# A change to a kernel

A Trainium2 kernel in raw Bass. Each change is traced through the code before it is run; then its result is given, and at the end why.

## The inputs

From the reference program:

~~~python
D_MODEL = 1024
BATCH = 1
SEQ = 512
DEPTH = 2
DEC_BATCH = 1
DEC_SEQ = 32
PAST_LEN = 256
CHUNK = 64
Q_BLOCK = 128
EPS = 1e-6
ROPE_BASE = 10000.0
F32 = jnp.float32
N_AB = DEPTH // 2
N_CD = DEPTH // 2
RET_HEADS = 4
RET_DK = 64
RET_DV = 128
SB_HEADS = 8
SB_DH = 64
BAND_HEADS = 8
BAND_DH = 64
BAND_CHUNKS = 8
BAND_WINDOW = BAND_CHUNKS * CHUNK
REL_CLIP = 128
SSD_HEADS = 8
SSD_P = 64
SSD_GROUPS = 2
SSD_N = 128
SSD_CONV = 4
SSD_INNER = SSD_HEADS * SSD_P
SSD_CONV_DIM = SSD_INNER + 2 * SSD_GROUPS * SSD_N
D_FF = 2816
RET_QK_W = RET_HEADS * RET_DK
RET_V_W = RET_HEADS * RET_DV
SB_W = SB_HEADS * SB_DH
BAND_W = BAND_HEADS * BAND_DH
AB_IN = 2 * RET_QK_W + 2 * RET_V_W + 3 * SB_W
AB_OUT = RET_V_W + SB_W
CD_IN = 3 * BAND_W + SSD_INNER + SSD_CONV_DIM + SSD_HEADS
CD_OUT = BAND_W + SSD_INNER
kernel_name = 'hybrid_streaming_encoder_step'
~~~

The reference program's inputs, by name, type and shape:

~~~text
x_prompt: float32 [1, 512, 1024]
x_sample: float32 [1, 32, 1024]
state_ret: float32 [1, 1, 4, 64, 128]
cache_sb_k: float32 [1, 1, 256, 8, 64]
cache_sb_v: float32 [1, 1, 256, 8, 64]
cache_band_k: float32 [1, 1, 256, 8, 64]
cache_band_v: float32 [1, 1, 256, 8, 64]
state_ssm: float32 [1, 1, 8, 64, 128]
state_conv: float32 [1, 1, 3, 1024]
norm_g: float32 [2, 3, 1024]
ffn_w_in: float32 [2, 2, 1024, 5632]
ffn_w_out: float32 [2, 2, 2816, 1024]
final_g: float32 [1024]
w_in_ab: float32 [1, 1024, 3072]
ret_gain: float32 [1, 512]
w_out_ab: float32 [1, 1024, 1024]
w_in_cd: float32 [1, 1024, 3080]
rel_bias: float32 [1, 8, 257]
conv_w: float32 [1, 4, 1024]
conv_b: float32 [1, 1024]
dt_bias: float32 [1, 8]
a_log: float32 [1, 8]
d_skip: float32 [1, 8]
ssd_gain: float32 [1, 512]
w_out_cd: float32 [1, 1024, 1024]
~~~

## The kernel

This version passes the check below. Parts that the changes do not touch are left out, as marked.

~~~python
from contextlib import ExitStack
import numpy as np
import concourse.bass as bass
from concourse import mybir
ALU = mybir.AluOpType
ACT = mybir.ActivationFunctionType
AXX = mybir.AxisListType.X
F32 = mybir.dt.float32
F32R = mybir.dt.float32r
P = 128
LP, LS = 512, 32
T = LP + LS
# ... lines 13 to 26 left out
TILES = LP // P
NORMS = 7
OFF = {0: 0, 1: 512, 3: 896, 2: 1024}
LEN = {j: LP - P * j for j in range(TILES)}
ZW = 1280
# ... lines 32 to 39 left out
def tables():
    c = np.zeros((P, NCONST), np.float64)
    r = np.arange(P)
    row, col = r[:, None], r[None, :]
# ... lines 44 to 50 left out
    same = row // 64 == col // 64
# ... lines 52 to 55 left out
    for h in range(RET_H):
# ... lines 57 to 59 left out
        half = slice(64 * (h % 2), 64 * (h % 2) + 64)
        at = C_QDEC + LS * (h // 2)
# ... lines 62 to 73 left out
def trunk(nc, ins, outs, ret_cdec):
    with ExitStack() as ctx:
        at = [(nc.sbuf_base + 63) // 64 * 64]
# ... lines 77 to 107 left out
        SC = DC * 0 + 2 * T * 4
        sq_t = place("sq_t", [4, T], F32, free_at)
        sk_t = place("sk_t", [4, T], F32, free_at + 8704)
        sv_n = place("sv_n", [5, 512], F32, free_at + 17408)
# ... lines 112 to 120 left out
        att = place("att", [ZW], F32, ssum_at)
# ... lines 122 to 124 left out
        ro = place("ro", [4, T], F32, a_at)
        rsq = place("rsq", [4, T], F32, a_at + 8704)
        se = [place("se0", [ZW], F32, tab_at + 8192), place("se1", [ZW], F32, tab_at),
              place("se2", [ZW], F32, u_at), place("se3", [ZW], F32, u_at + 23552)]
        sps = [place("sps0", [2, ZW], F32R, a_at + 4 * SC + 17408), place("sps1", [2, ZW], F32R, u_at + 5120)]
        cr = place("cr", [4, P], F32R, tg_at)
        CR_NEGT, CR_NEG1, CR_ID, CR_MASK = range(4)
        bq_t = place("bq_t", [4, T], F32, free_at)
        bk_t = place("bk_t", [4, T], F32, free_at + 8704)
        bv_n = place("bv_n", [5, 512], F32, free_at + 17408)
        bc_t = place("bc_t", [4, T], F32, a_at + 2 * SC)
        dtn = place("dtn", [5, 40], F32, free_at + 27648)
        cs = place("cs", [DC, 3], F32, a_at + 4 * SC + 28480)
        cnew = place("cnew", [DC, 2, 3], F32, a_at + 4 * SC + 28576)
        cd_end = free_at + 28448
        zs = place("zs", [4, T], F32, a_at + 4 * SC)
        xs_n = place("xs_n", [5, 512], F32, a_at + 4 * SC + 8704)
        b_n = place("b_n", [5, 256], F32, a_at + 4 * SC + 18944)
        xpad = place("xpad", [2, 550], F32, a_at + 4 * SC + 24064)
        cacc = place("cacc", [547], F32, a_at)
        dtda = place("dtda", [T], F32, a_at + SC)
        dtl = place("dtl", [T], F32, a_at + SC + 2176)
        dtr = place("dtr", [T], F32, sil_at)
        hl = place("hl", [SSD_H, P], F32, ssum_at)
        cbm = place("cbm", [SSD_G, P], F32, ssum_at + 4096)
        eg = place("eg", [2, 24], F32, ssum_at + 5120)
        ea = place("ea", [1], F32, ssum_at + 6400)
        seg = place("seg", [SSD_H, P], F32, tg_at)
        xd = place("xd", [512], F32, a_at)
        xw = place("xw", [512], F32, a_at + 2048)
        yn = place("yn", [512], F32, a_at + 4096)
        yt = place("yt", [512], F32, a_at + 6144)
        sst = place("sst", [2, 512], F32, a_at + 4 * SC + 24064)
        yq = place("yq", [4, T], F32, a_at + 4 * SC + 8704)
        yout = place("yout", [DC, T], F32, a_at)
        bqz = place("bqz", [4, 2, LS], F32, sil_at)
        bst = place("bst", [2, 3, 2], F32, sil_at + 1024)
        pr = [place("pr0", [2, 512], F32, ssum_at), place("pr1", [2, 512], F32, a_at + 36352)]
        pt = place("pt", [2, 512], F32, tg_at)
        bsm = place("bsm", [2, PAST + LS], F32, u_at)
        kb_t = place("kb_t", [4, PAST], F32, u_at + 10240)
        vb_n = place("vb_n", [2, 512], F32, u_at + 14336)
        assert max(ab_end, cd_end) <= nc.sbuf_usable_end, (ab_end, cd_end, nc.sbuf_usable_end)
        ps = ctx.enter_context(nc.psum_tensor("ps", [P, 8, 512], F32))
        psf = ps[:].rearrange("p b n -> p (b n)")
        def bank(b, lo=0, hi=512, r0=0, r1=P):
            return ps[r0:r1, b, lo:hi]
        def pair(b):
            return ps[:, b:b + 2, 0:HT]
        def halves(ap):
            return ap.rearrange("p (a b) -> p a b", a=2)
        def sem(name):
            return ctx.enter_context(nc.semaphore(name))
        def C(at_, n=P, r0=0, r1=P):
            return const[r0:r1, at_:at_ + n]
        x_loaded = [sem(f"x_loaded{m}") for m in range(DC)]
        par_loaded, const_loaded, tab_loaded = sem("par_loaded"), sem("const_loaded"), sem("tab_loaded")
        cache_loaded, bt_loaded, cdc_loaded = sem("cache_loaded"), sem("bt_loaded"), sem("cdc_loaded")
        raw_loaded = [sem("raw_loaded0"), sem("raw_loaded1")]
        w_high = sem("w_high")
        w_split = [sem("w_split0"), sem("w_split1")]
        prod_done = [sem("prod_done0"), sem("prod_done1")]
        evac = [sem("evac0"), sem("evac1")]
        u_high, u_ready = sem("u_high"), sem("u_ready")
        first_loaded, ones_ready, ss_part = sem("first_loaded"), sem("ones_ready"), sem("ss_part")
        sq_done, ss_added, ss_total, rms_root, rstd_ready = (
            sem("sq_done"), sem("ss_added"), sem("ss_total"), sem("rms_root"), sem("rstd_ready"))
        sil_done, glu_done, act_high, act_ready = (
            sem("sil_done"), sem("glu_done"), sem("act_high"), sem("act_ready"))
        out_done = sem("out_done")
        y_ready = sem("y_ready")
        dve_step, act_step, pool_step = sem("dve_step"), sem("act_step"), sem("pool_step")
        conv_src, tp_done, tp_free = sem("conv_src"), sem("tp_done"), sem("tp_free")
        rot_src, rot_done, rot_free, rg_ready = sem("rot_src"), sem("rot_done"), sem("rot_free"), sem("rg_ready")
        rs_done, rs_att, ro_done, ro_evac, ro_sq, ro_ss, ro_root, ret_mix, cr_ready = (
            sem("rs_done"), sem("rs_att"), sem("ro_done"), sem("ro_evac"), sem("ro_sq"), sem("ro_ss"),
            sem("ro_root"), sem("ret_mix"), sem("cr_ready"))
        kt_done, kd_ready, st_done, st_ready = sem("kt_done"), sem("kd_ready"), sem("st_done"), sem("st_ready")
        qs_ready, skv_out = sem("qs_ready"), [sem("skv_out0"), sem("skv_out1")]
        rqk_ready, half_done, half_free = sem("rqk_ready"), sem("half_done"), sem("half_free")
        z_done, sb_ln, sb_sp, sb_high, cum_done, sb_w, so_done, so_mix = (
            sem("z_done"), sem("sb_ln"), sem("sb_sp"), sem("sb_high"), sem("cum_done"), sem("sb_w"),
            sem("so_done"), sem("so_mix"))
        conv_acc, conv_out, dt_evac, dt_ln, dt_ready, dtn_done, dtn_ready, a_neg = (
            sem("conv_acc"), sem("conv_out"), sem("dt_evac"), sem("dt_ln"), sem("dt_ready"), sem("dtn_done"),
            sem("dtn_ready"), sem("a_neg"))
        z_silu = sem("z_silu")
        g_done, g_exp, cb_done, hl_ready, seg_done, seg_exp, m_ready, xw_ready, y_done, y_sum, yt_done, yz_done = (
            sem("g_done"), sem("g_exp"), sem("cb_done"), sem("hl_ready"), sem("seg_done"), sem("seg_exp"),
            sem("m_ready"), sem("xw_ready"), sem("y_done"), sem("y_sum"), sem("yt_done"), sem("yz_done"))
        s_scaled, sst_ready, sst_loaded, yss_done, y_root, ssd_mix = (
            sem("s_scaled"), sem("sst_ready"), sem("sst_loaded"), sem("yss_done"), sem("y_root"), sem("ssd_mix"))
        bq_ready = sem("bq_ready")
        bs_done, b_max, b_exp, b_norm, bp_done, bp_copied, bo_done, band_mix, bt_masked = (
            sem("bs_done"), sem("b_max"), sem("b_exp"), sem("b_norm"), sem("bp_done"), sem("bp_copied"),
            sem("bo_done"), sem("band_mix"), sem("bt_masked"))
        y_sq, conv_left = sem("y_sq"), sem("conv_left")
        stages = []
        for f in range(2):
            stages += [(ins["wf_in"][f, 0], GC, DC), (ins["wf_out"][f, 0], DC // 2, GC),
                       (ins["wf_in"][f, 1], GC, DC), (ins["wf_out"][f, 1], DC // 2, GC)]
            if f == 0:
                stages += [(ins["w_ab"], 12, DC), (ins["w_abo"][0], DC // 2, DC // 2),
                           (ins["w_abo"][1], DC // 2, DC // 2)]
        for f in range(2, 4):
            stages += [(ins["wf_in"][f, 0], GC, DC), (ins["wf_out"][f, 0], DC // 2, GC),
                       (ins["wf_in"][f, 1], GC, DC), (ins["wf_out"][f, 1], DC // 2, GC)]
            if f == 2:
                stages += [(ins["w_bv"], 2, DC), (ins["w_dt"], 1, DC), (ins["w_cd"], 10, DC),
                           (ins["w_cdo"][0], DC // 2, DC // 2), (ins["w_cdo"][1], DC // 2, DC // 2)]
        STAGE = {}
        pairs, slot = 0, [0, 0]
        for n, (arr, count, K) in enumerate(stages):
            lone = arr is ins["w_dt"]
            STAGE[n] = (pairs, slot[0], slot[1], count, K, lone)
            pairs += count
            slot = [slot[0] + count, slot[1] + (0 if lone else count)]
        FFN_STAGE = [0, 7, 11, 20]
        AB_IN, AB_RET, AB_OUT, CD_V, CD_DT, CD_IN, CD_SSD, CD_OUT = 4, 5, 6, 15, 16, 17, 18, 19
        BAND = [(c, t) for c in range(3) for t in range(TILES)] + [(3, TILES)] + [(3, t) for t in range(TILES)]
        BAND_N = len(BAND)
        IN_AT = {0: 20, 1: 21, 2: 22, 3: 23}
        SECOND_AT = [6, 10, 15]
        FIRST_OUT = [p_ - 4 + sum(q < p_ for q in SECOND_AT) for p_ in range(BAND_N)]
# ... lines 249 to 254 stand in the diff
            if count >= 2:
                with eng.Fori(0, count // 2) as i:
                    for j in range(2):
                        body(2 * i + j, (first + j) % 2, i, j)
            if count % 2:
                body(count - 1, (first + count - 1) % 2, count // 2, 0)
        ctx.enter_context(nc.allow_non_contiguous_dma(reason="small tables"))
        block = ctx.enter_context(nc.Block())
        @block.sync
        def _(sp):
            for n, (arr, count, K) in enumerate(stages):
                first, c0, c1, _, _, lone = STAGE[n]
                width = (1 if lone else 2) * K * P
                def load(i, par_, *_):
                    sp.dma_start(wraw[:, par_, 0:width], arr[i]).then_inc(raw_loaded[par_], 16)
                def load_after(i, par_, *_):
                    sp.wait_ge(w_split[1], c1 + i - 1)
                    load(i, par_)
                if n == 0:
                    sp.dma_start(wraw[:, 0, 0:K * P], arr[0][:, 0:K * P]).then_inc(first_loaded, 16)
                    for m in range(1, DC, 2):
                        sp.dma_start(x[:, m, :], ins["x"][m]).then_inc(x_loaded[m], 16)
                    sp.dma_start(wraw[:, 0, K * P:2 * K * P], arr[0][:, K * P:2 * K * P]).then_inc(raw_loaded[0], 16)
                    sp.wait_ge(x_loaded[DC - 1], 16)
                    load(1, 1)
                    with sp.Fori(1, count // 2) as it:
                        for j in range(2):
                            load_after(2 * it + j, j)
                    load_after(count - 1, (count - 1) % 2)
                elif n == CD_IN:
                    for i in range(count):
                        if i == 1:
                            sp.wait_ge(w_split[0], c0)
                        sp.wait_ge(w_split[1], c1 + max(i - 1, 0))
                        load(i, (first + i) % 2)
                else:
                    pairs_loop(sp, n, load_after)
        @block.gpsimd
        def _(pool):
            high = ctx.enter_context(pool.register("highs"))
            pool.reg_mov(high, 0)
            for n, (arr, count, K) in enumerate(stages):
                first, c0, c1, _, _, lone = STAGE[n]
                per = 1 if lone else 2
                def split(i, par_, it, j):
                    start = n == 0 and isinstance(i, int) and i == 0
                    if not start:
                        pool.wait_ge(raw_loaded[par_], 16 * ((first + j) // 2 + 1 + it))
                    for s in range(per):
                        if start:
                            pool.wait_ge((first_loaded, raw_loaded[0])[s], 16)
                        if not isinstance(i, int) or (c0, c1)[s] + i:
                            pool.wait_ge(prod_done[s], (c0, c1)[s] + i)
                        pool.reg_add(high, high, 1)
                        raw = wraw[:, par_, s * K * P:(s + 1) * K * P]
                        nc.gpsimd.tensor_scalar(wh[:, s, 0:K * P], raw, 1.0, 1.0, ALU.mult,
                                                ALU.mult).then_inc(w_high, 1)
                        pool.wait_ge(w_high, pool.snap(high))
                        nc.gpsimd.tensor_tensor(wl[:, s, 0:K * P], raw, wh[:, s, 0:K * P].bitcast(F32),
                                                ALU.subtract).then_inc(w_split[s], 1)
                if n == 0:
                    split(0, 0, 0, 0)
                    split(1, 1, 0, 1)
                    with pool.Fori(1, count // 2) as it:
                        for j in range(2):
                            split(2 * it + j, j, it, j)
                    split(count - 1, (count - 1) % 2, count // 2, 0)
                else:
                    pairs_loop(pool, n, split)
        @block.tensor
        def _(pe):
            def product(s, c, K, act_t, ready, base, k0=0, mixes=None, b0=0):
                pe.wait_ge(w_split[s], c + 1)
                if not isinstance(c, int) or c:
                    pe.wait_ge(evac[s], c)
                for k in range(K):
                    if ready is not None:
                        pe.wait_ge(ready, mixes[k] if mixes else base + k + 1)
                    for w, parts in ((wh, (0, 1)), (wl, (0,))):
                        for part in parts:
# ... lines 335 to 340 left out
            def half_product(s, c, K, act_t, half, b):
                if half == 0:
                    pe.wait_ge(w_split[s], c + 1)
                for k in range(K):
                    for w, parts in ((wh, (0, 1)), (wl, (0,))):
                        for part in parts:
# ... lines 347 to 360 left out
            def run(stage, act_t, ready, base, lo=0, hi=None, body=None):
                _, c0, c1, count, K, _ = STAGE[stage]
                hi = count if hi is None else hi
                if hi - lo == 1:
                    product(0, c0 + lo, K, act_t, ready, base)
                    product(1, c1 + lo, K, act_t, ready, base)
# ... lines 367 to 369 left out
                with pe.Fori(lo, hi) as i:
                    product(0, c0 + i, K, act_t, ready, base)
                    product(1, c1 + i, K, act_t, ready, base)
                    if body:
                        body(i - lo)
# ... lines 375 to 379 left out
            def opening():
# ... lines 381 to 383 left out
                for k in range(K):
                    pe.wait_ge(u_ready, k + 1)
                    for w, parts in ((wh, (0, 1)), (wl, (0,))):
                        for part in parts:
# ... lines 388 to 468 left out
            def ret_scores(h):
# ... lines 470 to 473 left out
                else:
                    pe.wait_ge(rs_att, RET_SEQ[h - 1])
                pe.wait_ge(rqk_ready, 3 + c)
                for j in (0, 1, 3, 2):
                    last = nc.tensor.matmul(psf[:, OFF[j]:OFF[j] + LEN[j]],
                                            rqk[b:b + 64, 2 + c, j * P:(j + 1) * P], rqk[b:b + 64, c, j * P:LP],
                                            start=(j != 3), stop=True, skip_group_check=True)
                last.then_inc(rs_done, 1)
            def ret_scores_sample():
                pe.wait_ge(kd_ready, 4)
                pe.wait_ge(qs_ready, 1)
                for h in range(RET_H):
                    last = nc.tensor.matmul(bank(5, h * LS, (h + 1) * LS, 0, LS), rqk[:, 2 + h // 2, LP:T],
                                            qz[:, h // 2, h % 2, :], start=True, stop=True, skip_group_check=True)
                last.then_inc(rs_done, 1)
            def ret_out(h):
                pe.wait_ge(rs_att, RET_SEQ[h])
                if h == 0:
                    pe.wait_ge(evac[1], c1 + 7)
                else:
                    pe.wait_ge(ro_evac, RET_SEQ[h - 1])
                for j in range(TILES):
                    last = nc.tensor.matmul(bank(3, j * P, 512), rv_n[:, j, h * P:(h + 1) * P],
                                            att[:, OFF[j]:OFF[j] + LEN[j]], start=(j == 0), stop=(j == TILES - 1))
                last.then_inc(ro_done, 1)
            def ret_out_sample():
                pe.wait_ge(rs_att, 2)
                pe.wait_ge(cache_loaded, 16)
                pe.wait_ge(qs_ready, 1)
                for h in range(RET_H):
                    o = bank(5, P + h * LS, P + (h + 1) * LS)
                    nc.tensor.matmul(o, rv_n[0:LS, 4, h * P:(h + 1) * P], att_s[0:LS, h, :],
                                     start=True, stop=False, skip_group_check=True)
                    last = nc.tensor.matmul(o, s0[:, h // 2, :], qs[:, h // 2, h % 2, :],
                                            start=False, stop=True, skip_group_check=True)
                last.then_inc(ro_done, 1)
            def ret_sums(h):
                pe.wait_ge(ro_sq, RET_SEQ[h])
                if h == 0:
                    pe.wait_ge(kd_ready, 4)
                else:
                    pe.wait_ge(ro_root, h + 1)
                nc.tensor.matmul(bank(4), C(C_ONE), rsq[:, h, 0:LP], start=True, stop=True).then_inc(ro_ss, 1)
            def ret_sums_sample():
                pe.wait_ge(ro_sq, 2)
                nc.tensor.matmul(bank(5, 0, P), C(C_ONE), rsq[:, :, LP:T], start=True, stop=True).then_inc(ro_ss, 1)
            def ret_state():
                pe.wait_ge(ro_root, 1)
                for c in range(2):
                    for j in range(TILES):
                        for h in (2 * c, 2 * c + 1):
                            b = 64 * (h % 2)
                            nc.tensor.matmul(bank(5, c * P, (c + 1) * P, b, b + 64), kd[:, j, h * 64:(h + 1) * 64],
                                             rv_n[:, j, h * P:(h + 1) * P], start=(j == 0), stop=(j == TILES - 1),
                                             skip_group_check=True)
                for h in range(RET_H):
                    c, b = h // 2, 64 * (h % 2)
                    last = nc.tensor.matmul(bank(5, 256 + c * P, 256 + (c + 1) * P, b, b + 64),
                                            kd[0:LS, 4, h * 64:(h + 1) * 64],
                                            rv_n[0:LS, 4, h * P:(h + 1) * P], start=True, stop=True,
                                            skip_group_check=True)
                last.then_inc(st_done, 1)
            def stick_z(p_):
                h = HEADS[p_]
                B = 512 * 3 * (p_ % 2)
                if p_ == 0:
                    pe.wait_ge(rs_att, 5)
                    pe.wait_ge(evac[0], c0 + 11)
                    pe.wait_ge(cr_ready, 4)
                elif p_ == 1:
                    pe.wait_ge(ro_evac, 5)
                    pe.wait_ge(ro_root, 5)
                    pe.wait_ge(st_ready, 2)
                else:
                    pe.wait_ge(sb_w, p_ - 1)
                if p_ == 2:
                    pe.wait_ge(evac[1], c1 + 11)
                if p_ == 4:
                    pe.wait_ge(cache_loaded, 48)
                    pe.wait_ge(qs_ready, 2)
# ... lines 554 to 567 stand in the diff
                            at_ = B + 256 * kt + 2 * LS * c
                            nc.tensor.matmul(psf[:, at_:at_ + 2 * LS], kc_t[:, c, kt * P:(kt + 1) * P],
                                             sqz[:, c, :, :], start=(c == 0 and kt == 0), stop=False,
                                             skip_group_check=True)
                        at_ = B + 512 + 2 * LS * c
                        nc.tensor.matmul(psf[0:LS, at_:at_ + 2 * LS], sk_t[:, c, LP:T],
                                         sqz[:, c, :, :], start=(c == 0), stop=False,
                                         skip_group_check=True)
                    for hh in range(SB_H):
                        at_ = B + 512 + LS * hh
                        last = nc.tensor.matmul(psf[0:LS, at_:at_ + LS], C(C_ID, LS, 0, LS),
                                                C(C_MASKNEG, LS, 0, LS), start=False, stop=False,
                                                skip_group_check=True)
                last.then_inc(z_done, 1)
            def stick_cum(p_):
                h = HEADS[p_]
# ... lines 584 to 600 stand in the diff
                        n = P if kt < 2 else LS
                        o = psf[0:n, B + 256 * kt:B + 256 * (kt + 1)]
                        last = nc.tensor.matmul(o, C(C_NEGT, n, 0, n), S[0:n, 256 * kt:256 * (kt + 1)], start=False,
                                                stop=(kt == 2), skip_group_check=True)
                        for k2 in range(kt + 1, 3):
                            n2 = P if k2 < 2 else LS
                            nc.tensor.matmul(o, C(C_NEG1, n, 0, n2), S[0:n2, 256 * k2:256 * (k2 + 1)],
                                             start=False, stop=(k2 == 2), skip_group_check=True)
                last.then_inc(cum_done, 1)
            def stick_out(p_, before):
                two = (p_ - 1, p_)
                pe.wait_ge(sb_w, p_ + 1)
                if before:
# ... lines 614 to 627 stand in the diff
                pe.wait_ge(sb_w, p_ + 1)
                pe.wait_ge(so_mix, before)
                for c in range(4):
                    for kt in range(3):
                        n = P if kt < 2 else LS
                        for hh in (2 * c, 2 * c + 1):
                            b = 64 * (hh % 2)
                            v = vc_n[:, kt, hh * 64:(hh + 1) * 64] if kt < 2 else sv_n[0:LS, 4, hh * 64:(hh + 1) * 64]
                            at_ = 256 * kt + LS * hh
                            last = nc.tensor.matmul(bank(6, c * LS, (c + 1) * LS, b, b + 64), v,
                                                    W[0:n, at_:at_ + LS], start=(kt == 0), stop=(kt == 2),
                                                    skip_group_check=True)
                last.then_inc(so_done, 1)
            _, r0, r1, _, KR, _ = STAGE[AB_RET]
            def ret_product(j):
                m, half = j // 2, j % 2
                s, c = m % 2, (r0, r1)[m % 2] + m // 2
                if half:
                    pe.wait_ge(half_free, len(chunks) + m + 1)
                elif m == 0:
                    pe.wait_ge(half_free, len(chunks))
                    pe.wait_ge(ret_mix, 4)
                else:
                    q = m - 1
                    pe.wait_ge(evac[q % 2], (r0, r1)[q % 2] + q // 2 + 1)
                half_product(s, c, KR, a, half, 7)
            keys_turn(0)
            part_a(0)
            ret_scores(0)
            part_b(0)
            keys_turn(1)
            part_a(1)
            ret_out(0)
            ret_scores_sample()
            part_b(1)
            ret_scores(1)
            part_a(2)
            ret_out_sample()
            part_b(2)
            ret_out(1)
            part_a(3)
            ret_scores(2)
            ret_sums_sample()
            part_b(3)
            ret_sums(0)
            ret_state()
            part_a(4)
            ret_out(2)
            part_b(4)
            ret_scores(3)
            ret_sums(1)
            part_a(5)
            ret_out(3)
            part_b(5)
            ret_sums(2)
            part_a(6)
            ret_sums(3)
            part_b(6)
            part_a(7)
            stick_z(0)
            part_b(7)
            stick_z(1)
            part_a(8)
            part_b(8)
            stick_cum(0)
            part_a(9)
            part_b(9)
            stick_z(2)
            ret_product(0)
            ret_product(1)
            stick_cum(1)
            for p_ in range(2, LAST):
                stick_z(p_ + 1)
                ret_product(2 * p_ - 2)
                stick_cum(p_)
                ret_product(2 * p_ - 1)
                if p_ == 2:
                    stick_out(1, 0)
                elif p_ == 4:
                    stick_out(3, 1)
# ... lines 708 to 760 left out
            def ssd_sums(t):
                n = P if t < TILES else LS
                r = slice(t * P, t * P + n)
# ... lines 764 to 767 left out
                nc.tensor.matmul(bank(1, 0, 8, 0, n), C(C_LE, n, 0, n), da, start=True, stop=True,
                                 skip_group_check=True)
                nc.tensor.matmul(bank(1, 8, 16, 0, n), C(C_GT, n, 0, n), da, start=True, stop=True,
                                 skip_group_check=True)
                nc.tensor.matmul(bank(1, 16, 24), C(C_ONE, P, 0, n), da, start=True, stop=True,
                                 skip_group_check=True)
                for g in range(SSD_G):
                    last = nc.tensor.matmul(bank(1, 256 + g * P, 256 + g * P + n, 0, n), bc_t[:, g, r],
                                            bc_t[:, 2 + g, r], start=True, stop=True, skip_group_check=True)
                last.then_inc(cb_done, 1)
                pe.wait_ge(hl_ready, t + 1)
                for h in range(SSD_H):
                    last = nc.tensor.matmul(bank(2 + h // 4, (h % 4) * P, (h % 4) * P + n, 0, n),
                                            hl[0:n, h, 0:n], C(C_LE, n, 0, n), start=True, stop=True,
                                            skip_group_check=True)
                last.then_inc(seg_done, 1)
            def ssd_states(t):
                n = P if t < TILES else LS
                r = slice(t * P, t * P + n)
# ... lines 787 to 792 left out
                S = sst[:, 0 if t < TILES else 1, :]
                for g in range(SSD_G):
                    nc.tensor.matmul(bank(4, g * 256, (g + 1) * 256, 0, n), bc_t[:, 2 + g, r],
                                     S[:, g * 256:(g + 1) * 256], start=True, stop=True, skip_group_check=True)
                pe.wait_ge(xw_ready, t + 1)
                for g in range(SSD_G):
                    last = nc.tensor.matmul(bank(6, g * 256, (g + 1) * 256), b_n[0:n, t, g * P:(g + 1) * P],
                                            xw[0:n, g * 256:(g + 1) * 256], start=True, stop=True,
                                            skip_group_check=True)
                last.then_inc(s_scaled, 1)
            def ssd_out(t):
                n = P if t < TILES else LS
                pe.wait_ge(m_ready, t + 1)
                for h in range(SSD_H):
                    last = nc.tensor.matmul(bank(5, h * 64, (h + 1) * 64, 0, n), seg[0:n, h, 0:n],
                                            xd[0:n, h * 64:(h + 1) * 64], start=True, stop=True,
                                            skip_group_check=True)
# ... lines 810 to 826 left out
            def band_s(n):
                c, t = BAND[n]
                B = 2 + 2 * (n % 2)
# ... lines 830 to 835 left out
                if t < TILES:
                    w = (t + 1) * P
                    for e in range(2):
                        r = slice(64 * e, 64 * e + 64)
                        last = nc.tensor.matmul(bank(B + e, 0, w), bq_t[r, c, t * P:(t + 1) * P], bk_t[r, c, 0:w],
                                                start=True, stop=True)
                else:
                    pe.wait_ge(cdc_loaded, 64)
                    pe.wait_ge(bq_ready, 1)
                    for g in range(2):
                        for i in range(2):
                            nc.tensor.matmul(bank(B + g, 0, PAST, 64 * i, 64 * i + 64), bqz[:, 2 * g + i, :, :],
                                             kb_t[:, 2 * g + i, :], start=True, stop=True, skip_group_check=True)
                        for i in range(2):
                            last = nc.tensor.matmul(bank(B + g, PAST, PAST + LS, 64 * i, 64 * i + 64),
                                                    bqz[:, 2 * g + i, :, :], bk_t[:, 2 * g + i, LP:T],
                                                    start=True, stop=True, skip_group_check=True)
# ... lines 853 to 872 left out
            def band_out(n):
# ... lines 874 to 878 left out
                if t < TILES:
                    for j in range(t + 1):
                        for e in range(2):
                            h, b = 2 * c + e, 64 * e
                            last = nc.tensor.matmul(bank(1, t * P, (t + 1) * P, b, b + 64),
                                                    bv_n[:, j, h * 64:(h + 1) * 64], pt[:, e, j * P:(j + 1) * P],
                                                    start=(j == 0), stop=(j == t), skip_group_check=True)
                else:
                    for cc in range(4):
                        for j in range(3):
                            m = P if j < 2 else LS
                            for e in range(2):
                                h, b = 2 * cc + e, 64 * e
                                v = vb_n[:, j, h * 64:(h + 1) * 64] if j < 2 else bv_n[0:LS, 4, h * 64:(h + 1) * 64]
                                at_ = j * P + LS * (h % 4)
                                last = nc.tensor.matmul(bank(1, cc * LS, (cc + 1) * LS, b, b + 64), v,
                                                        pt[0:m, h // 4, at_:at_ + LS], start=(j == 0), stop=(j == 2),
                                                        skip_group_check=True)
# ... lines 897 to 953 left out
        def _(act):
# ... lines 955 to 989 left out
            def take_turned(dst, lo):
                act.wait_ge(tp_done, turned[0] + 1)
                nc.scalar.copy(dst[:, 0:TILES, lo:lo + P], bank(6).rearrange("p (t c) -> p t c", t=TILES))
                nc.scalar.copy(dst[0:LS, 4, lo:lo + P], bank(7, 0, P, 0, LS)).then_inc(tp_free, 1)
# ... lines 994 to 1004 left out
            for c in range(4):
                act.wait_ge(evac[c % 2], STAGE[AB_IN][1 + c % 2] + 2 + c // 2 + 1)
                act.dma_start(outs["sv"][c], tg[:, c % 2, :]).then_inc(skv_out[c % 2], 16)
                take_turned(sv_n, c * P)
# ... lines 1009 to 1037 left out
            def stick_parts(h):
                return [(slice(0, P), slice(0, ZW))] if h < SB_H else [
                    (slice(0, P), slice(0, 512)), (slice(0, LS), slice(512, 768))]
            def stick_ln(p_):
# ... lines 1042 to 1050 left out
                B = 512 * 3 * (p_ % 2)
                S = se[p_ % 4]
                for r, cc in stick_parts(HEADS[p_]):
                    last = nc.scalar.activation(S[r, cc], psf[r, B + cc.start:B + cc.stop], ACT.Abs)
                link(last)
                for r, cc in stick_parts(HEADS[p_]):
                    e = S[r, cc]
                    last = nc.scalar.activation(e, e, ACT.Exp, scale=-1.0)
                link(last)
                for r, cc in stick_parts(HEADS[p_]):
                    e = S[r, cc]
                    last = nc.scalar.activation(e, e, ACT.Ln, bias=par[r, P_EPS + 1:P_EPS + 2])
                last.then_inc(sb_ln, 1)
            def stick_w(p_):
                act.wait_ge(cum_done, p_ + 1)
                act.wait_ge(sb_sp, p_ + 1)
                B = 512 * 3 * (p_ % 2)
                S = se[p_ % 4]
                for r, cc in stick_parts(HEADS[p_]):
                    last = nc.scalar.activation(S[r, cc], psf[r, B + cc.start:B + cc.stop], ACT.Exp)
                last.then_inc(sb_w, 1)
            stick_ln(0)
            for p_ in range(LAST + 1):
# ... lines 1074 to 1080 left out
                if p_ == 4:
                    for c in range(4):
                        act.dma_start(outs["sk"][c], sk_t[:, c, :]).then_inc(out_done, 16)
# ... lines 1084 to 1196 left out
        def _(dve):
# ... lines 1198 to 1249 left out
            def ffn(f, n):
                inv_rms(n)
                for g in range(G):
# ... lines 1253 to 1255 left out
                    with dve.Fori(0, GC) as i:
# ... lines 1257 to 1262 left out
                        hi = a[:, bass.ds(i, 1), 0, :].rearrange("p a t -> p (a t)")
                        lo = a[:, bass.ds(i, 1), 1, :].rearrange("p a t -> p (a t)")
                        split(hi, lo, tg[:, 1, :], act_high, done + i + 1, act_ready)
# ... lines 1266 to 1305 left out
            def part(n, half):
                s, p_ = chunks[n]
                cols_ = slice(half * HT, (half + 1) * HT)
# ... lines 1309 to 1311 left out
                elif p_ < 10:
                    dst, factor = sq_t[:, 2 * (p_ - 8) + s, cols_], DH ** -0.5
                else:
                    dst, factor = sk_t[:, 2 * (p_ - 10) + s, cols_], 1.0
# ... lines 1316 to 1321 left out
            def ret_keys(c):
                dve.wait_ge(kt_done, c + 1)
                kdec = C(C_KDEC, 16).rearrange("p (t h) -> p t h", h=4)[:, :, 2 * c:2 * c + 2]
                V.tensor_tensor(kd[:, 0:TILES, c * P:(c + 1) * P].rearrange("p t (h d) -> p t h d", h=2),
                                bank(4).rearrange("p (t h d) -> p t h d", t=TILES, h=2),
                                kdec.unsqueeze(3).broadcast_to([P, TILES, 2, 64]), ALU.mult).then_inc(kd_ready, 1)
                ks = const[0:LS, C_KDEC + 16 + 2 * c:C_KDEC + 18 + 2 * c]
                V.tensor_tensor(kd[0:LS, 4, c * P:(c + 1) * P].rearrange("p (h d) -> p h d", h=2),
                                bank(5, 0, P, 0, LS).rearrange("p (h d) -> p h d", h=2),
                                ks.unsqueeze(2).broadcast_to([LS, 2, 64]), ALU.mult).then_inc(kd_ready, 1)
            RET_SEQ = [1, 3, 4, 5]
            def ret_att(h):
# ... lines 1334 to 1336 left out
                for j in range(TILES):
                    last = V.tensor_tensor(att[:, OFF[j]:OFF[j] + LEN[j]], psf[:, OFF[j]:OFF[j] + LEN[j]],
                                           tab[:, A_DEC + LP * h:A_DEC + LP * h + LEN[j]], ALU.mult)
# ... lines 1340 to 1373 left out
            def stick_parts(h):
                return [(slice(0, P), slice(0, ZW))] if h < SB_H else [
                    (slice(0, P), slice(0, 512)), (slice(0, LS), slice(512, 768))]
            def stick_log(p_):
                h = HEADS[p_]
                dve.wait_ge(sb_ln, p_ + 1)
                B = 512 * 3 * (p_ % 2)
                S = se[p_ % 4]
                for r, cc in stick_parts(h):
                    last = V.scalar_tensor_tensor(S[r, cc], psf[r, B + cc.start:B + cc.stop], 0.0, S[r, cc],
# ... lines 1384 to 1389 left out
            def stick_split(p_):
                if HEADS[p_] == SB_H:
                    return
                S = se[p_ % 4]
# ... lines 1394 to 1396 left out
                V.tensor_scalar(sps[p_ % 2][:, 0, :], S[:, :], 1.0, None, ALU.mult).then_inc(sb_high, 1)
                dve.wait_ge(sb_high, high[0])
                V.tensor_tensor(sps[p_ % 2][:, 1, :], S[:, :], sps[p_ % 2][:, 0, :].bitcast(F32),
# ... lines 1400 to 1413 left out
            def ret_add(j):
                m, half = j // 2, j % 2
                s = m % 2
                cols_ = slice(half * HT, (half + 1) * HT)
# ... lines 1418 to 1427 left out
            for i in range(2):
                r = slice(64 * i, 64 * i + 64)
# ... lines 1430 to 1452 left out
            for to, at_ in ((CR_NEGT, C_NEGT), (CR_NEG1, C_NEG1), (CR_ID, C_ID), (CR_MASK, C_MASKNEG)):
                V.tensor_scalar(cr[:, to, :], C(at_), 1.0, None, ALU.mult).then_inc(cr_ready, 1)
# ... lines 1455 to 1464 left out
            for i in range(2):
                r = slice(64 * i, 64 * i + 64)
                last = V.tensor_copy(sqz[r, :, i, :], sq_t[r, :, LP:T])
# ... lines 1468 to 1555 left out
            def part_evac(n):
                m, half = n // 2, n % 2
                s, p_ = chunks[m]
                cols_ = slice(half * HT, (half + 1) * HT)
# ... lines 1560 to 1567 left out
            def heads(ap, n, width=64):
                return ap.unsqueeze(2).broadcast_to([n, SSD_H, width])
            def head_rows(ap, n=P):
                return ap[0:n, :].rearrange("p (h d) -> p h d", h=SSD_H)
            def ssd_gates(t):
# ... lines 1573 to 1575 left out
                V.tensor_tensor(hl[0:n, :, 0:n], C(C_GT, n, 0, n).unsqueeze(1).broadcast_to([n, SSD_H, n]),
                                heads(dtn[0:n, t, 32:40], n, n), ALU.mult).then_inc(hl_ready, 1)
            def ssd_inputs(t):
# ... lines 1579 to 1587 left out
                link(V.tensor_tensor(cbm[0:n, :, 0:n], bank(1, 256, 512, 0, n).rearrange(
                    "p (g c) -> p g c", g=2)[:, :, 0:n], C(C_LE, n, 0, n).unsqueeze(1).broadcast_to(
                    [n, SSD_G, n]), ALU.mult))
                V.tensor_tensor(head_rows(yt, n), X3, heads(par[0:n, P_DSKIP:P_DSKIP + 8], n), ALU.mult)
            def ssd_matrix(t):
                n = P if t < TILES else LS
                dve.wait_ge(seg_exp, t + 1)
                for g in range(SSD_G):
                    sg = seg[0:n, 4 * g:4 * g + 4, 0:n]
                    last = V.tensor_tensor(sg, sg, cbm[0:n, g:g + 1, 0:n].broadcast_to([n, 4, n]), ALU.mult)
                last.then_inc(m_ready, 1)
            def ssd_sum(t):
                n = P if t < TILES else LS
                S = sst[:, 0 if t < TILES else 1, :]
# ... lines 1602 to 1609 left out
                V.tensor_tensor(head_rows(S), head_rows(S), heads(eg[:, t % 2, 16:24], P),
                                ALU.mult).then_inc(sst_ready, 1)
                dve.wait_ge(sst_ready, 2 * t + 1)
                V.tensor_tensor(S, bank(6), S, ALU.add).then_inc(sst_ready, 1)
# ... lines 1614 to 1664 left out
            def ssd_add(j):
                m, half = j // 2, j % 2
                s = m % 2
                cols_ = slice(half * HT, (half + 1) * HT)
# ... lines 1669 to 1674 left out
            def band_max(n):
                c, t = BAND[n]
                B = 2 + 2 * (n % 2)
# ... lines 1678 to 1683 left out
                for e in range(2):
                    bias = bt[:, 2 * c + e, (3 - t) * P:512] if t < TILES else bsm[:, e, :]
                    V.tensor_tensor_reduce(pr[n % 2][:, e, 0:w], bank(B + e, 0, w), bias, -1.0, 3e38,
# ... lines 1687 to 1697 left out
            def band_mix_(n):
                c, t = BAND[n]
                dve.wait_ge(bo_done, n + 1)
                if t < TILES:
                    src, hi, lo = bank(1), a[:, 4 + c, 0, 0:LP], a[:, 4 + c, 1, 0:LP]
                else:
                    src = bank(1, 0, P).rearrange("p (c q) -> p c q", c=4)
                    hi, lo = a[:, 4:8, 0, LP:T], a[:, 4:8, 1, LP:T]
                link(V.tensor_scalar(hi, src, 1.0, None, ALU.mult))
                V.tensor_tensor(lo, src, hi.bitcast(F32), ALU.subtract).then_inc(band_mix, 1)
# ... lines 1708 to 1713 left out
            for n in range(BAND_N):
# ... lines 1715 to 1726 left out
                if n == 4:
                    for i in range(2):
                        r = slice(64 * i, 64 * i + 64)
# ... lines 1730 to 1742 left out
def kernel(x_prompt, x_sample, state_ret, cache_sb_k, cache_sb_v, cache_band_k, cache_band_v,
# ... lines 1744 to 1815 left out
    def part(k, lo, hi):
        return np.ascontiguousarray(rows[k][lo:hi]).reshape(1, 1, hi - lo, 8, 64)
# ... lines 1818 to 1828 left out
~~~

## The check

Each version is built for the chip and then run in the instruction-level simulator with its race detector on. The run must end, and the outputs must be finite and agree with the reference within bounds. A version can fail by a data race, a semaphore race, a deadlock, NaN or inf, wrong values, a read of memory that it has not written, or a refusal by the build. The simulator fills memory that was never written with NaN and refuses most reads of bytes that still belong to an earlier tile.

## Change 1, to the kernel above

~~~diff
--- before.py
+++ after.py
@@ -249,6 +249,9 @@
         CD_CHUNKS = 12
         HALVES_AB, HALVES_CD = 10 + DC, 10 + DC + CD_CHUNKS
         HEADS = list(range(4)) + [SB_H] + list(range(4, SB_H))
+        UNIT = [[(3, 3), (3, 2), (3, 1), (3, 0), (0, 0)], [(2, 2), (2, 1), (2, 0), (1, 1), (1, 0)]]
+        def block_at(e, i):
+            return 512 * e + P * i if i < 4 else 1024 + P * e
         LAST = SB_H
         def pairs_loop(eng, n, body):
             first, _, _, count, _, _ = STAGE[n]
@@ -554,14 +557,20 @@
                     pe.wait_ge(evac[0], c0 + 12)
                     pe.wait_ge(evac[1], c1 + 12)
                 if h < SB_H:
-                    c, b = h // 2, 64 * (h % 2)
-                    for j in (0, 1, 3, 2):
-                        nc.tensor.matmul(psf[:, B + OFF[j]:B + OFF[j] + LEN[j]],
-                                         sk_t[b:b + 64, c, j * P:(j + 1) * P], sq_t[b:b + 64, c, j * P:LP],
-                                         start=(j != 3), stop=False, skip_group_check=True)
-                    for j in range(TILES):
-                        last = nc.tensor.matmul(psf[:, B + OFF[j]:B + OFF[j] + P], cr[:, CR_ID, :],
-                                                cr[:, CR_MASK, :], start=False, stop=False, skip_group_check=True)
+                    c, unit = h // 2, UNIT[h % 2]
+                    for n in range(5):
+                        for e, i in ((0, (n + 4) % 5), (1, n)):
+                            t, j = unit[i]
+                            r, o = slice(64 * e, 64 * e + 64), B + block_at(e, i)
+                            nc.tensor.matmul(psf[:, o:o + P], sk_t[r, c, j * P:(j + 1) * P],
+                                             sq_t[r, c, t * P:(t + 1) * P], start=(i == 0 or (i == 4 and e == 0)),
+                                             stop=False, skip_group_check=True)
+                    for e in range(2):
+                        for i, (t, j) in enumerate(unit):
+                            if t == j:
+                                o = B + block_at(e, i)
+                                last = nc.tensor.matmul(psf[:, o:o + P], cr[:, CR_ID, :], cr[:, CR_MASK, :],
+                                                        start=False, stop=False, skip_group_check=True)
                 else:
                     for c in range(4):
                         for kt in range(2):
@@ -584,17 +593,26 @@
                 B = 512 * 3 * (p_ % 2)
                 pe.wait_ge(sb_sp, p_ + 1)
                 if h < SB_H:
-                    for j in range(TILES):
-                        o = B + OFF[j]
-                        for part in range(2):
-                            S = sps[p_ % 2][:, part, :]
-                            last = nc.tensor.matmul(psf[:, o:o + LEN[j]], cr[:, CR_NEGT, :],
-                                                    S[:, OFF[j]:OFF[j] + LEN[j]], start=False,
-                                                    stop=(part == 1 and j == TILES - 1), skip_group_check=True)
-                            for jj in range(j + 1, TILES):
-                                last = nc.tensor.matmul(psf[:, o + P * (jj - j):o + LEN[j]], cr[:, CR_NEG1, :],
-                                                        S[:, OFF[jj]:OFF[jj] + LEN[jj]], start=False,
-                                                        stop=(part == 1 and jj == TILES - 1), skip_group_check=True)
+                    parts = [sps[p_ % 2][:, part, :] for part in range(2)]
+                    for lo, hi in ((0, 512), (512, 1024), (1024, ZW)):
+                        for S in parts:
+                            nc.tensor.matmul(psf[:, B + lo:B + hi], cr[:, CR_NEGT, :], S[:, lo:hi], start=False,
+                                             stop=False, skip_group_check=True)
+                    end = (4, 3)[h % 2]
+                    for n in range(1, end):
+                        for e in range(2):
+                            lo = 512 * e + P * (n - 1)
+                            for S in parts:
+                                o = psf[:, B + lo + P:B + 512 * e + P * end]
+                                last = nc.tensor.matmul(o.rearrange("p (n c) -> p n c", c=P), cr[:, CR_NEG1, :],
+                                                        S[:, lo:lo + P].unsqueeze(1).broadcast_to([P, end - n, P]),
+                                                        start=False, stop=(n == end - 1), skip_group_check=True)
+                    if h % 2:
+                        for S in parts:
+                            diag = S[:, 0:1024].rearrange("p (e c) -> p e c", e=2)[:, :, 3 * P:4 * P]
+                            last = nc.tensor.matmul(psf[:, B + 1024:B + ZW].rearrange("p (e c) -> p e c", e=2),
+                                                    cr[:, CR_NEG1, :], diag, start=False, stop=True,
+                                                    skip_group_check=True)
                 else:
                     S = se[p_ % 4]
                     for kt in range(3):
@@ -614,14 +632,14 @@
                     pe.wait_ge(so_mix, before)
                 else:
                     pe.wait_ge(evac[1], c1 + 12)
-                for j in range(TILES):
-                    for q in two:
-                        h = HEADS[q]
-                        b = 64 * (h % 2)
-                        last = nc.tensor.matmul(bank(6, j * P, 512, b, b + 64),
-                                                sv_n[:, j, h * 64:(h + 1) * 64],
-                                                se[q % 4][:, OFF[j]:OFF[j] + LEN[j]],
-                                                start=(j == 0), stop=(j == TILES - 1))
+                c = HEADS[p_] // 2
+                for q in two:
+                    for i, (t, j) in enumerate(UNIT[HEADS[q] % 2]):
+                        for e in range(2):
+                            h, b, at_ = 2 * c + e, 64 * e, block_at(e, i)
+                            last = nc.tensor.matmul(bank(6, t * P, (t + 1) * P, b, b + 64),
+                                                    sv_n[:, j, h * 64:(h + 1) * 64], se[q % 4][:, at_:at_ + P],
+                                                    start=(t == j), stop=(j == 0), skip_group_check=True)
                 last.then_inc(so_done, 1)
             def stick_out_sample(p_, before):
                 W = se[p_ % 4]
~~~

### Trace

1. Hunks in order.
 - Hunk 1: adds `UNIT`, ten (query tile t, key tile j) pairs in two lists, and `block_at(e, i)`, column offsets in 0..1279.
 - Hunk 2 (`stick_z`): each prompt turn now scores five 128×128 blocks for two heads of chunk c; touches `sk_t`, `sq_t`, `cr` and three PSUM banks from B.
 - Hunk 3 (`stick_cum`): new accumulation from `sps[p_ % 2]` into the same banks, with a broadcast moving operand.
 - Hunk 4 (`stick_out`): bank 6, `sv_n` and `se[q % 4]`, indexed by blocks. No semaphore line changes in any hunk.

2. Layout. For i<4, `512 * e + P * i` gives 0..511 for e=0 and 512..1023 for e=1; i=4 gives 1024 and 1152. Ten blocks tile 0..1279 with no overlap, which is ZW. With B=0 the banks are 0, 1, 2; with B=1536 they are 3, 4, 5. The old `OFF` layout filled the same 1280 columns, so `stick_ln`, `stick_log` and `stick_w`, elementwise over `slice(0, ZW)`, meet no unwritten column.

3. Coverage. The union of the units is (3,3..0), (0,0), (2,2..0), (1,1), (1,0): all ten causal blocks once. `HEADS` is 0,1,2,3,8,4,5,6,7, so turns 0,1 serve c=0, turns 2,3 c=1, turn 4 the sample, 5,6 c=2 and 7,8 c=3. Each pair has one even and one odd h, hence both units. Every pair of heads is complete.

4. Does reading both row halves of chunk c outrun the producer? `part` writes `sq_t[:, 2 * (p_ - 8) + s, cols_]` and likewise `sk_t` over all partitions, so a chunk's two heads arrive together. Turn 0 waits `pe.wait_ge(evac[0], c0 + 11)`, covering product 10 of stream 0, which is key chunk 0. Turn 2 waits `evac[1], c1 + 11`, key chunk 1. Before turn 5, `evac[0], c0 + 12` and `evac[1], c1 + 12` cover chunks 2 and 3. Query chunks come at products 8 and 9, earlier in each stream. Closed.

5. Start flags of the scores. The order is (e,i) = (0,4),(1,0); (0,0),(1,1); (0,1),(1,2); (0,2),(1,3); (0,3),(1,4). Starts fall on (0,4) in bank B+2, (1,0) in bank B+1 and (0,0) in the first bank. (1,4) writes 1152..1279 without start: could it add to stale data? The Trainium skill's PSUM page says `first_mm` clears the whole 2 KiB bank over the written quadrants; (0,4) did that with M=128, and it set only columns 1024..1151. (1,4) therefore overwrites. Blocks i=1..3 also find clear bits after their bank's i=0 start. Closed.

6. Row tiles. e=0 contracts partitions 0..63 and e=1 64..127, so neighbours may run side by side in the array. The PSUM page warns that writes from different row tiles into one bank at once collide. Neighbouring banks relative to B are: 2,1,0,1,0,1,0,1,0,2. No two neighbours with different e share a bank. Bank 2 is written by row tile 0 at place one and by row tile 1 at place ten. Can those overlap? The TensorE page states that matmuls start and complete in program order; between them row tile 0 runs four further matmuls, the last being (0,3), so (0,4) has drained from its rows before (1,4) starts. The rotation `(n + 4) % 5` gives this spacing. The mask matmuls that follow use all 128 rows, so they need both row tiles; they begin in the first bank while the last score writes bank 2. Closed.

7. Masks. Diagonal blocks are i=0,4 in unit 0 and i=0,3 in unit 1, for each e. `cr[:, CR_ID, :]` by `cr[:, CR_MASK, :]` adds onto set bits. The old code put the mask on the first P columns of each `OFF[j]`, which are the diagonals with the same key-row, query-column orientation. `last` is the final mask, and completion in program order makes `z_done` cover everything. Closed.

8. `stick_cum`, triangular part. Slices 0..511, 512..1023 and 1024..1279 get `CR_NEGT` times both parts of `S`. Each stays in a bank and has at most 512 columns; the triangular product is columnwise, so joining blocks of different queries is sound.

9. `stick_cum`, full blocks. Unit 0: end=4. n=1 has source i=0 (j=3) and destinations i=1..3, shape [P,3,P]; n=2 has source 1 and destinations 2..3; n=3 has source 2 and destination 3. So (3,0) receives keys 3, 2 and 1, and (0,0) receives none. Unit 1: end=3. n=1 adds block 0 to blocks 1 and 2, n=2 adds block 1 to block 2, all t=2. Then `diag` takes columns 384..511 and 896..1023, the (1,1) blocks of both heads, into 1024..1279, the (1,0) blocks. The old sum was over jj>j for one query column, which is the same sum. Closed.

10. Operand shapes. The destination `"p (n c) -> p n c"` is [P, end-n, P] and the moving operand is [P, 1→end-n, P] with step 0 in a later dimension and a contiguous inner run. The SBUF page lets later dimensions be element steps along the partition, so a zero step asks for no partition move; a repeated read is harmless. The stationary and moving operands are both F32R tiles as before. `diag` and its destination are both [P,2,P]. No illegal form shows.

11. Stop flags. In unit 0 nothing in 1024..1279 receives `stop=True`. Does this leave a group open that matters? The PSUM page measures `last_mm` as without effect, and every such matmul carries `skip_group_check=True`. Old columns 0..127 never received a stop either, though their bank did. Turns 5 and 7 leave bank 5 in this state, and later `band_s` writes bank 5 with a start and without the skip. What the check keeps for skipped groups is not in the printed lines; the bits themselves are cleared by that start. This stays a small open risk.

12. Ordering of the accumulation. `sb_sp` is awaited before the first write, after Abs and the log step have read PSUM. The `ret_product` calls in between use bank 7, so no start clears bits in the score banks. `sps` carries all 1280 columns, written by `sb_high` and the following subtraction. Closed.

13. `stick_out`. p_=1 gives `two=(0,1)`, c=0. q=0: (3,3) starts t=3, (3,2), (3,1), (3,0) add, then (0,0) starts and stops t=0. q=1: (2,2) starts, (2,1), (2,0) add; (1,1) starts, (1,0) adds. Each start clears bits over the bank in rows b..b+63, but only after the previous query tile's sum is complete; data survives a clear. e=0 and e=1 occupy different quadrants, so neither clears the other. All four 128-column tiles are written for both heads, in the positions the old code used. `se[0]` and `se[1]` are both ready at `sb_w >= 2`; p_=3 uses 2 and 3, p_=6 uses 1 and 2, p_=8 uses 3 and 0. These are the buffers the old loop read, so the life of each buffer is unchanged. Closed.

14. Precision. Scores still contract 64 fp32 values, sums still use both split parts, and output still adds at most four key tiles, in reverse key order. Only rounding can differ.

15. Weighing. No read, wait or flag leads to a failure. The riskiest new access is (1,4) sharing bank B+2 with (0,4) from another row tile; it is closed by `start=(i == 0 or (i == 4 and e == 0))` for the bits and by `(n + 4) % 5` for the spacing. The residue is the unstopped bank and the broadcast operand. The forecast is a pass.

Verdict before the run: it passes the check (chance of passing: 85 in 100).

### Result

The version failed with a data race.

~~~text
PsumBankConflict: PSUM bank conflict (core 0): PE WRITE(ps) and the earlier PE WRITE(ps) both use PSUM bank 2, partitions 0-31, and nothing orders them: the earlier instruction is PE instruction #4346 and engine PE is only synchronized with PE instructions through #4321. PSUM collision: two Tensor Engine matmuls from different row tiles (stationary operands at SBUF partitions 0 and 64, tiling mode 64x128) write the same PSUM bank quadrant (partitions 0-127 and 0-127) without ordering. The PE array runs different row tiles of one tiling mode concurrently; on trn2 this is NRT error 1004 (PSUM_COLLISION) at 4 or more fp32 columns per matmul and silently wrong sums at 1-2 columns.
Prior Instruction I-3874 :  PE Matmult wait:S[cr_ready]>=4 out=[dt.float32@ps_set+1024:[[4096, 128], [1, 128]]] in=[dt.float32@sq_t_66_set:[[2176, 64], [1, 128]], dt.float32@sk_t_67_set:[[2176, 64], [1, 128]]] start_tensor_calc=True stop_tensor_calc=False tile_size=(64, 128) tile_position=(0, 0) 
Current Instruction I-3883 :  PE Matmult out=[dt.float32@ps_set+1152:[[4096, 128], [1, 128]]] in=[dt.float32@sq_t_66_set+139264:[[2176, 64], [1, 128]], dt.float32@sk_t_67_set+139264:[[2176, 64], [1, 128]]] start_tensor_calc=False stop_tensor_calc=False tile_size=(64, 128) tile_position=(64, 0) 
~~~

## Trying a fix

The message names PSUM bank 2 and two `stick_z` score matmuls. The earlier, I-3874 (#4346), is block (0,4): it writes columns 1024..1151 from row tile 0. The current, I-3883, is (1,4): it writes 1152..1279 from row tile 64. `block_at` puts every fifth block into bank B+2, and the loop over `e` changes row tile between them. Step 6 counted four intervening matmuls as spacing, but row tiles of one mode run concurrently, and PE is synchronized with itself only through #4321. A repair can make (1,4) wait for the completion of (0,4). Each head has 640 columns, so three banks cannot separate the heads; a semaphore on (0,4) keeps the layout. All eight prompt turns share this loop. The other blocks keep one row tile per bank.

~~~diff
--- before.py
+++ after.py
@@ -210,4 +210,5 @@
             sem("dtn_ready"), sem("a_neg"))
         z_silu = sem("z_silu")
+        z_tail = sem("z_tail")
         g_done, g_exp, cb_done, hl_ready, seg_done, seg_exp, m_ready, xw_ready, y_done, y_sum, yt_done, yz_done = (
             sem("g_done"), sem("g_exp"), sem("cb_done"), sem("hl_ready"), sem("seg_done"), sem("seg_exp"),
@@ -563,7 +564,12 @@
                             t, j = unit[i]
                             r, o = slice(64 * e, 64 * e + 64), B + block_at(e, i)
-                            nc.tensor.matmul(psf[:, o:o + P], sk_t[r, c, j * P:(j + 1) * P],
-                                             sq_t[r, c, t * P:(t + 1) * P], start=(i == 0 or (i == 4 and e == 0)),
-                                             stop=False, skip_group_check=True)
+                            if e == 1 and i == 4:
+                                pe.wait_ge(z_tail, h + 1)
+                            score = nc.tensor.matmul(psf[:, o:o + P], sk_t[r, c, j * P:(j + 1) * P],
+                                                     sq_t[r, c, t * P:(t + 1) * P],
+                                                     start=(i == 0 or (i == 4 and e == 0)),
+                                                     stop=False, skip_group_check=True)
+                            if e == 0 and i == 4:
+                                score.then_inc(z_tail, 1)
                     for e in range(2):
                         for i, (t, j) in enumerate(unit):
~~~

The increment fires when (0,4) completes, and (1,4) cannot start before it. Prompt heads run in order 0..7 and the sample adds nothing, so `h + 1` is exact in every turn. The next increment follows the wait in PE order, and the increment precedes its wait, so no deadlock arises. One semaphore is added. Reuse of a score bank two turns later is already behind `sb_w`. Unstopped groups and the broadcast operand remain small risks. Chance of passing: 88 in 100.

The patched version passed the check.

The added lines make (1,4) wait for the completion of (0,4) in every prompt turn, which cures the reported fault, and the pass bears this out; the patched version was not run on a chip. The block layout and the row-tile alternation stay.

## Why change 1 failed

The rule that decides the case stands in the message and on the Trainium skill's PSUM page: different row tiles of one tiling mode may not write one bank × quadrant at the same time, and software must order them. Before the change each prompt turn scored one head, from one row tile.

Whether a chip would be harmed is unclear (not run): an actual overlap gives error 1004, but the TensorE page says matmuls complete in program order.

The trace in hindsight. Step 6 went wrong. It found the exact pair and asked "Can those overlap?", then closed it with "(0,4) has drained from its rows before (1,4) starts". That turned spacing and in-order completion into an ordering. In-order completion does not make a later matmul wait for an earlier one, and the PSUM page asks for "synchronization between them"; the printed hunk has no wait or increment between the ten scores. Step 15 repeated the error by naming `(n + 4) % 5` as the closing line: the rotation only moves the two writes apart.

Step 6 also said that four row-tile-0 matmuls stand between the pair. That count is right, but it proves distance only.

Step 11 named the unstopped bank as a small risk. The patched version keeps those flags and passes, which settles it for the checker only.

To carry over. When a change puts matmuls from different row tiles of one tiling mode into one PSUM bank and quadrant, look for a semaphore wait, direct or through a chain over other engines, or an explicit drain, that puts the later one after the completion of the earlier one; distance in the instruction stream and in-order completion do not count as that ordering for the checker.
